# A change to a kernel

A Trainium2 kernel in raw Bass. Each change is traced through the code before it is run; then its result is given, and at the end why.

## The inputs

From the reference program:

~~~python
D_MODEL = 1024
BATCH = 1
SEQ = 1024
DEPTH = 1
DEC_BATCH = 8
DEC_SEQ = 4
PAST_LEN = 512
PAGE_SIZE = 128
HEAD_DIM = 64
MIX_W = D_MODEL
RW_W = MIX_W // 2
ATT_W = MIX_W - RW_W
RW_HEADS = RW_W // HEAD_DIM
ATT_HEADS = ATT_W // HEAD_DIM
IDX_HEADS = 4
IDX_DIM = 64
MAX_TOPK = 256
Q_BLOCK = 128
W_LORA = 64
A_LORA = 64
G_LORA = 128
GN_EPS = 64e-5
LN_EPS = 1e-5
D_FF = 11 * D_MODEL // 4
CONV_W = 3
NUM_BUCKETS = 32
MAX_DISTANCE = 128
DEEPNORM_ALPHA = (2 * DEPTH) ** 0.25
DEEPNORM_BETA = (8 * DEPTH) ** -0.25
SHIFT_COLS = 3 * RW_W + W_LORA + A_LORA + G_LORA
ATT_COLS = 3 * ATT_W + IDX_HEADS * IDX_DIM + IDX_DIM + IDX_HEADS
IN_COLS = SHIFT_COLS + ATT_COLS
kernel_name = 'rwkv7_dsa_hybrid_step'
~~~

The reference program's inputs, by name, type and shape:

~~~text
x_prompt: float32 [1, 1024, 1024]
x_sample: float32 [8, 4, 1024]
cache_k: float32 [1, 40, 128, 8, 64]
cache_v: float32 [1, 40, 128, 8, 64]
cache_kidx: float32 [1, 40, 128, 64]
page_table: int32 [8, 4]
state_wkv: float32 [1, 8, 8, 64, 64]
state_shift: float32 [1, 8, 1, 1792]
state_conv: float32 [1, 8, 2, 2816]
rel_bias: float32 [32, 8]
w_in: float32 [1, 1024, 3652]
shift_mu: float32 [1, 1792]
rw_w0: float32 [1, 512]
rw_w_up: float32 [1, 64, 512]
rw_a0: float32 [1, 512]
rw_a_up: float32 [1, 64, 512]
rw_g_up: float32 [1, 128, 512]
rw_k_k: float32 [1, 512]
rw_k_a: float32 [1, 512]
rw_r_k: float32 [1, 8, 64]
rw_gn_g: float32 [1, 512]
rw_gn_b: float32 [1, 512]
w_out: float32 [1, 1024, 1024]
ln1_g: float32 [1, 1024]
ln1_b: float32 [1, 1024]
ffn_w_up: float32 [1, 1024, 5632]
ffn_conv_w: float32 [1, 3, 2816]
ffn_conv_b: float32 [1, 2816]
ffn_w_down: float32 [1, 2816, 1024]
ln2_g: float32 [1, 1024]
ln2_b: float32 [1, 1024]
~~~

## The kernel

This version passes the check below. Parts that the changes do not touch are left out, as marked.

~~~python
import math
from contextlib import ExitStack
import numpy as np
import concourse.bass as bass
from concourse import mybir
F32 = mybir.dt.float32
F16 = mybir.dt.float16
I32 = mybir.dt.int32
U32 = mybir.dt.uint32
ALU = mybir.AluOpType
ACT = mybir.ActivationFunctionType
AX = mybir.AxisListType
P = 128
DM = 1024
# ... lines 15 to 18 left out
KT = DM // P
D = 64
H = 8
HP = H // 2
# ... lines 23 to 51 left out
G0 = CO0 + 1700
# ... lines 53 to 78 left out
FIRST_ITEM = {12: (("derive", 0),), 22: (("place", 0), ("lmix", 0)), 23: (("lmix", 1), ("lshift", 0)),
              24: (("lshift", 1), ("ltanh", 0), ("scale", 0, 0)), 25: (("ltanh", 1), ("scale", 0, 1), ("shift", 0, 0)),
              26: (("square", 0), ("scale", 0, 2), ("shift", 0, 1)), 27: (("ss", 0), ("ln", 0), ("shift", 0, 2)),
              28: (("norm", 0), ("gate", 0)), 29: (("scan", 0), ("exp", 0, 0), ("exp", 0, 1)), 30: (("km", 0), ("fin", 0, 0)),
              31: (("fin", 0, 1), ("fin", 0, 2))}
# ... lines 84 to 134 left out
            b.add(("index", j, k0, h), "act")
            if (n, h) == WI_STEP:
                b.add(("wi", 0), "act")
        if n in BIAS_STEPS:
            b.add(BIAS_STEPS[n], "act")
    for k in range(2):
        b.add(("sindex", k), "act")
    b.add(("row", SL_V, 0), "act")
    token_rows(SL_V, "act", 1, 0, lambda: [b.add(("sisum", k), "dve") for k in range(2)])
    token_rows(SL_V + 1, "act")
    for s in range(SL_Q, SL_RW + 6):
        cols(s)
    cols(SL_RW + 6, (0,))
    for kind, u in att_order():
        if kind == "col":
            b.add(("col", SL_RW + 6, 1, u), "act")
            b.last_of_slab[SL_RW + 6] = len(b.by) - 1
            continue
        if kind == "rw":
            rw_step_banks(b, *u)
            continue
        if kind[0] == "s":
            sample_banks(b, kind, u)
            continue
        j, hp = UNITS[u]
        if kind == "lg":
            for q in range(1 if j < 4 else 2):
                for h in (2 * hp, 2 * hp + 1):
                    b.add(("lg", j, h, q), "dve")
        if kind == "pt":
            for h in (2 * hp, 2 * hp + 1):
                for q in range(len(blocks4(j))):
                    b.add(("pt", j, h, q), pt_by(j, h, q))
        if kind == "av":
            b.add(("av", j, hp), "dve")
    rw_banks(b)
    late_banks(b, cols, token_rows)
    return b
def sample_banks(b, kind, g):
    if kind == "slogits":
        for k in (1, 0):
            b.add(("slg", g, k), "dve")
    if kind == "sprobs":
        for k in range(2):
            b.add(("spt", g, k), "act")
    if kind == "svalues":
        b.add(("sav", g), "act")
    if kind == "sheads":
        b.add(("sat", g), "act")
NI = 2 * HP
# ... lines 185 to 196 stand in the diff
             (2, "tl", 3): ("zx",), (2, "sm", 1): ("zwt",), (2, "am"): ("zws",), (2, "xi"): ("zy",), (2, "bv"): ("zst",), (2, "lp", 1): ("zcen",),
             (3, "bo"): ("zout",), (2, "gh"): ("zvar",), (2, "exp", 0): ("zrstd",), (3, "lx", 3): ("zfo",), (3, "tl", 1): ("zmxl",)}
RW_DRAIN = (
    ("lp", "b", 3), ("ch", "c", 1), ("rstd", "d"), ("ch", "c", 2), ("lx", "b", 3), ("ch", "c", 3), ("lp", "b", 4), ("ch", "c", 4), ("zg", "d"),
    ("fo", "d", 0), ("fo", "d", 1), ("fo", "d", 2), ("ch", "c", 5), ("lx", "b", 4), ("ch", "c", 6), ("lp", "b", 5), ("mxl", "d"), ("y", "c"),
    ("ch", "c", 7), ("lx", "b", 5), ("cen", "c"), ("wz", "b"), ("var", "c"), ("gh", "b"), ("ry", "b"), ("ch", "b", 0), ("rstd", "c"),
    ("ch", "b", 1), ("split", "", 0), ("ch", "b", 2), ("ch", "b", 3), ("ch", "b", 4), ("ch", "b", 5), ("ch", "b", 6), ("fo", "c", 0), ("fo", "c", 1),
    ("y", "b"), ("split", "", 1), ("zg", "c"), ("fo", "c", 2), ("cen", "b"), ("mxl", "c"), ("ch", "b", 7), ("out", "b", 0), ("var", "b"),
    ("out", "b", 1), ("rstd", "b"), ("zg", "b"), ("out", "b", 2), ("out", "b", 3), ("out", "b", 4), ("fo", "b", 0), ("fo", "b", 1),
    ("fo", "b", 2), ("mxl", "b"))
def rw_order():
    steps = []
    for k in range(1, NI + 1):
        items = {"p": k, "a": k - 1, "b": k - 2, "c": k - 3, "d": k - 4}
        for kind, who, *x in RW_PERIOD:
            if who == "z0":
                if k == 1:
                    steps.append((kind, 0))
                continue
            first = k == 1 and who == "a" and kind in ("fin", "norm", "exp", "km")
            if not 0 <= items[who] < NI or first:
                continue
            steps.append((kind, items[who], *x))
            steps += [(name, 0) for name in RW_SAMPLE.get((k, kind, *x), ())]
    first = [n for n, step in enumerate(RW_PERIOD) if step == RW_DRAIN[0]][0]
    items = {"a": NI, "b": NI - 1, "c": NI - 2, "d": NI - 3}
    for kind, who, *x in RW_PERIOD[:first]:
        if who in ("b", "c", "d"):
            steps.append((kind, items[who], *x))
    for kind, who, *x in RW_DRAIN:
        steps.append((kind, *x) if kind == "split" else (kind, items[who], *x))
    return steps
RW_BANKS = {
    "gate": (("zw", "act"), ("za", "act")), "ss": (("ss", "dve"),), "bo": (("bo", "dve"),), "bv": (("bv", "act"),),
    "am": (("am", 0, "act"), ("am", 1, "act")), "wz": (("wz", 0, "act"), ("wz", 1, "act")),
    "gh": (("gr", 0, "dve"), ("gr", 1, "dve"), ("h", 0, "dve"), ("h", 1, "dve")),
    "ry": (("y0", 0, "act"), ("y0", 1, "act")),
    "y": (("y", "dve"),), "cen": (("cen", "act"),), "var": (("var", "act"),), "zg": (("zg", "dve"),),
    "zgate": (("zzw", "dve"), ("zza", "dve"), ("zzg", "act")), "zsquare": (("zss", "dve"),), "zbo": (("zbo", "dve"),),
    "ztl": (("ztl", "act"),), "zsm": (("zsm", "dve"), ("zam", "dve")), "za2": (("za2", "act"), ("zbv", "act")),
    "zx": (("zx", "dve"),), "zwt": (("zwt", 0, "act"), ("zwt", 1, "act"), ("zz", "act")),
    "zws": (("zws", 0, "dve"), ("zws", 1, "dve")), "zy": (("zys", "act"), ("zyu", 0, "dve"), ("zyu", 1, "dve")),
    "zload": tuple(("zload", c, "act") for c in range(HP)), "zout": tuple(("zout", c, "act") for c in range(HP)),
    "zst": tuple(("zst", c, "dve") for c in range(HP)), "zcen": (("zcen", "act"),), "zvar": (("zvar", "act"),)}
def rw_step_banks(b, kind, i, *x):
    for name, *y, by in RW_BANKS.get(kind, ()):
        b.add((name, i, *y), by)
    if kind == "ch":
        b.add(("ch", i, *x), "dve")
    if kind == "tl":
        b.add(("tl", i, *x), "act")
    if kind == "sm":
        for h in range(2):
            b.add(("sm", i, *x, h), "dve")
    if kind == "lp":
# ... lines 252 to 254 left out
    if kind == "lx":
# ... lines 256 to 361 left out
    before, upto = j < t, j <= t
# ... lines 363 to 380 left out
def step_kernel(nc, i, o):
    ctx = ExitStack()
    with ctx:
# ... lines 384 to 387 left out
        def words(at, *shape):
            n = int(np.prod(shape))
            a = arena[:, at:at + n]
            if len(shape) == 2:
                return a.rearrange("p (a b) -> p a b", b=shape[1])
            if len(shape) == 3:
                return a.rearrange("p (a b c) -> p a b c", b=shape[1], c=shape[2])
            if len(shape) == 4:
                return a.rearrange("p (a b c d) -> p a b c d", b=shape[1], c=shape[2], d=shape[3])
            return a
# ... lines 398 to 405 left out
        MXH = [halves(MX0 + q * half, KT // 2, TOK) for q in range(2)]
        MXL = [halves(MX0 + q * half + half // 2, KT // 2, TOK) for q in range(2)]
# ... lines 408 to 410 left out
        UP0 = G0 + TOK * HSPILL
        HB = [G0 + TOK * h_slot(f) for f in range(FT)]
# ... lines 413 to 422 left out
        TF = [words(G0 + 4 * TH2 * q, 4, TH2) for q in range(3)]
        cursor = [CO0]
        def const(*shape):
            at = cursor[0]
            cursor[0] += int(np.prod(shape))
            assert cursor[0] <= G0
# ... lines 429 to 439 left out
        MU, W0, A0, KKP, KAP, RKP, GNG, GNB = (
# ... lines 441 to 453 left out
        QT = words(G0, HP, TOK)
        KTT = words(G0 + HP * TOK, HP, TOK)
        VT = words(G0 + 2 * HP * TOK, TQ + 1, H * D)
        IX0 = G0 + 2 * HP * TOK + (TQ + 1) * H * D
# ... lines 458 to 469 left out
        XF = words(G0, KT, TOK)
        OHT = words(G0 + KT * TOK, 3 * P)
        OHS = words(G0 + KT * TOK + 3 * P, NT, LS)
        RBI = words(G0 + KT * TOK + 3 * P + NT * LS, NT, H * NT)
        RBW = words(G0 + KT * TOK + 3 * P + NT * LS + NT * H * NT, H, P)
        BST = words(IX0, H, 3 * P)
        assert H * 3 * P <= NIX and KT * TOK + 3 * P + NT * LS + NT * H * NT + H * P <= IX0 - G0
        KIP = words(G0 + HP * TOK, NB // 2, PAST)
        QIB = words(G0 + HP * TOK + NB // 2 * PAST, NB // 2, 2 * NT * IH)
        SRL = words(G0 + HP * TOK + NB // 2 * PAST + P, LS)
# ... lines 480 to 510 left out
        freed = {"act": sem("freed_by_act"), "dve": sem("freed_by_dve")}
# ... lines 512 to 546 left out
        def emptied(eng, name):
            n = plan.number(name)
            eng.wait_ge(freed[plan.by[n]], plan.nth[n])
# ... lines 550 to 554 left out
        wkv_out, wkvs_out, rconsts_in, rawl_in, raw_in, zr_in, s_in, lowrank_in, mx_ready = (sem(n) for n in (
            "wkv_out", "wkvs_out", "rconsts_in", "rawl_in", "raw_in", "zr_in", "s_in", "lowrank_in", "mx_ready"))
# ... lines 557 to 667 left out
            if kind == "sheads" and g == 1:
                dve.wait_ge(aos_hi, 1)
                dve.scalar_tensor_tensor(MXL[1][:, :, T:TOK], AOS, XS, MXH[1][:, :, T:TOK], ALU.mult,
                                         ALU.subtract).then_inc(aos_lo, 1)
        def sample_queries(dve, link):
            dve.wait_ge(slab_lo, SL_OUT)
            link(dve.memset(QBD, 0.0))
            for hp in range(HP):
                for s2 in range(2):
                    s, h = slice(D * s2, D * s2 + D), 2 * hp + s2
                    last = dve.tensor_copy(QBD[s, :, hp, NT * h:NT * h + NT],
                                           QT[s, hp, T:TOK].rearrange("p (b t) -> p b t", t=NT))
            last.then_inc(qbd_ready, 1)
        def page_numbers(sp, r):
            at = [PG * (4 * (r % 2) + q) + g for q in range(4) for g in range(PG)]
            return [sp.value_load(PTB[0:1, n:n + 1], min_val=0, max_val=NPOOL - 1) for n in at]
        def load_pages(sp, r, q, pages):
            for g in range(PG):
                page = pages[PG * q + g]
                dst, cache = (SKB[q][:, g], i["kcache"]) if r < 2 else (SVB[q][:, g], i["vcache"])
                src = cache[bass.ds(page, 1)]
                src = src.rearrange("a p h s -> (a p) h s") if r < 2 else src.rearrange("a p n -> (a p) n")
                sp.dma_start(dst, src).then_inc(pages_in[q], 16)
        cursor = [WR0]
        def region(*shape):
            at = cursor[0]
            cursor[0] += int(np.prod(shape))
            return words(at, *shape)
        KS, RS, THA, SG = (region(HT) for _ in range(4))
        assert cursor[0] == WR0 + SW
        LOR = region(2, UC)
        KRB = region(3, HT)
        ONES2 = region(P)
        DCC = region(HP, 2 * TQ)
        assert cursor[0] <= WR0 + 3 * SW
        RAWL = words(cursor[0], 2, UC + 1)
        LL, E2, TM, TM2, KK = (region(HT) for _ in range(5))
        assert 2 * (UC + 1) <= 5 * HT
        RAW = region(3, HT + 1)
        VS, BE, GA = (region(HT) for _ in range(3))
        EX = region(8, C + 1)
        assert cursor[0] <= CO0
        KM = words(XT0 + 7680, HT)
        RESET = arena[:, XT0 + 7680 + HT:XT0 + 7680 + HT + HT // 2].bitcast(mybir.dt.bfloat16)
        assert 7680 + HT + HT // 2 <= KT * TOK
        WAUP = words(MX0 + half - 2 * TOK // 2, H * D)
        X1E = 5
        cursor[0] = G0 + X1E * DM
        YS, SQ, YC, RSTD, FO, GS, HD, RT = (region(HT) for _ in range(8))
        NORM = [(YS, SQ, YC, RSTD, FO)] * (NI - 1) + [tuple(words(XT0 + HT * n, HT) for n in range(5))]
# ... lines 718 to 724 stand in the diff
        ZTL = region(2, 3, D)
        assert cursor[0] <= END, cursor[0] - END
        SETS = (XT0, SET1)
        SM = [words(a, 8, 4, C) for a in SETS]
        TL = [words(a + 2048, 4, 3, P) for a in SETS]
        AM = [words(a + 3584, 8, C) for a in SETS]
        AL = [[words(a + 4096 + 512 * n, 8, C) for n in range(2)] for a in SETS]
        WZ = [words(a + 4096, 8, P) for a in SETS]
        TI = [words(a + 5120, 4, 2, C) for a in SETS]
        XI = [words(a + 5632, 8, C) for a in SETS]
        PP = [words(a + 6144, 2, 4, C // 2) for a in SETS]
        KB = [words(a + 6656, 8, 2, D) for a in SETS]
        GS3, HD3 = (a.rearrange("p (n i) -> p n i", i=D) for a in (GS, HD))
        RT3 = RT.rearrange("p (k t) -> p k t", t=P)
        cursor[0] = G0
        ZX = region(12, NS)
        ZE1, ZSQ, ZBE, ZGA, ZBON, ZGG, ZY, ZYC, ZRS, ZFO = (region(HP, NS) for _ in range(10))
        ZKR = region(HP, 2, NS)
        ZSM = region(2, 4, NS)
        ZAMS, ZIN, ZA2, ZXI = (region(2, NS) for _ in range(4))
        ZKB = region(2, 2, D)
        ZWT = region(2, 2, NS)
        ZZ = region(2, D)
        assert cursor[0] <= G0 + X1E * DM - 2048
        XZ = words(G0 + X1E * DM - 2048, HP, NB // 2, P)
        ZUE, ZVE = (words(G0 + X1E * DM - 2048 + 1024 * k, 2, NB * D) for k in range(2))
        SZ = words(G0 + X1E * DM, HP, NB * D)
        cursor[0] = SET1
        ZR, ZP = (region(12, NS) for _ in range(2))
        ZA = region(8, NS)
        ZLL, ZE2, ZE3, ZN, ZKK, ZKM = (region(HP, NS) for _ in range(6))
        ZRES = arena[:, cursor[0]:cursor[0] + HP * NS // 2].bitcast(mybir.dt.bfloat16)
        assert cursor[0] + HP * NS // 2 <= SET1 + 7680
        def rcon(name, *shape):
            at, n = RCONST_AT[name]
            a = RC[:, at:at + n]
            return a.rearrange("p (a b) -> p a b", b=shape[1]) if len(shape) == 2 else a
        MSM, ML, EYE2 = rcon("msm"), rcon("ml", 5, C), rcon("eye2")
        CEN, ZMSK, ZAM, EYE32, BSEL = (rcon(n) for n in ("cen", "zmsk", "zam", "eye32", "bsel"))
        BOTH = (slice(0, D), slice(D, P))
        flat = lambda a: a.rearrange("p a b -> p (a b)")
        per_entry = lambda a: a.rearrange("p (b i) -> p b i", i=D)
        kr_pair = lambda i: KRB[:, 0:2 + i % 2:1 + i % 2, :]
        def changed(a, l):
            return a.rearrange("p (n x m) -> p n x m", x=2, m=1 << l)[:, :, 1, :]
        def sampled(a):
            return a[:, T:UC].rearrange("p (b x) -> p b x", x=NT + 1)[:, :, 1:]
        def rw_raw_dma(sp, i):
            c, g = divmod(i, 2)
            for n, t in enumerate((c, 4 + c, 8 + c)):
                if g == 0:
                    sp.dma_start(RAW[:, n, 1:HT + 1], prw[t, :, 0:HT]).then_inc(raw_in, 16)
                else:
                    sp.dma_start(RAW[:, n, :], prw[t, :, HT - 1:T]).then_inc(raw_in, 16)
        def rw_first_sync(sp):
            emptied(sp, ("sat", 1))
            sp.wait_ge(aos_lo, 1)
            sp.wait_ge(outs_done, 16 * outs[0])
            sp.wait_ge(v_out, 32)
            for n in range(2):
                sp.dma_start(RAWL[:, n, 1:T + 1], prw[12 + n, :, 0:T]).then_inc(rawl_in, 16)
                sp.dma_start(RAWL[:, n, T + 1:UC + 1].rearrange("p (b x) -> p b x", x=NT + 1)[:, :, 1:],
                             prw[12 + n, :, T:TOK].rearrange("p (b t) -> p b t", t=NT)).then_inc(rawl_in, 16)
            rw_raw_dma(sp, 0)
            sp.dma_start(WAUP[0:D, :], i["w_up"]).then_inc(lowrank_in, 16)
            sp.dma_start(WAUP[D:P, :], i["a_up"]).then_inc(lowrank_in, 16)
            at, n = RCONST_AT["ones2"]
            sp.dma_start(ONES2, i["rconsts"][:, at:at + n]).then_inc(ones2_in, 16)
            sp.wait_ge(shifted, 3)
            rw_raw_dma(sp, 1)
        def rw_sync(sp, load_slab):
            sp.wait_ge(heads_lo, len(UNITS))
            n = RCONST_AT["msm"][1]
            sp.dma_start(RC[:, 0:n], i["rconsts"][:, 0:n]).then_inc(masks_in, 16)
            sp.dma_start(ZR, prw[0:12, :, T:TOK].rearrange("t p n -> p t n")).then_inc(zr_in, 16)
            sp.dma_start(GUP, i["g_up"]).then_inc(gup_in, 16)
            sp.dma_start(RC[:, n:], i["rconsts"][:, n:]).then_inc(rconsts_in, 16)
            state = lambda a, c, k, h: a[c].rearrange("(b k h o) i j -> k h (o i) b j", b=NB // 2, k=2, h=2)[k, h]
            for c in range(HP):
                for k, h in ((k, h) for k in range(2) for h in range(2)):
                    sp.dma_start(XZ[BOTH[k], c, :, D * h:D * h + D], state(i["wkv"], c, k, h)).then_inc(s_in, 16)
            def resid_tile(t):
                sp.dma_start(X1[:, t, :], i["x"][P * t:P * t + P]).then_inc(resid_in, 16)
            for n in range(2, NI):
                sp.wait_ge(shifted, 3 * n)
                rw_raw_dma(sp, n)
                if n == 3:
                    emptied(sp, ("zout", 0, HP - 1))
                    for c in range(HP):
                        for k, h in ((k, h) for k in range(2) for h in range(2)):
                            sp.dma_start(state(o["wkv_s"], c, k, h), XZ[BOTH[k], c, :, D * h:D * h + D]).then_inc(wkvs_out, 16)
                if n == 4:
                    sp.wait_ge(wkvs_out, 16 * 4 * HP)
                    sp.wait_ge(z_done, 1)
                if 4 <= n < NI:
                    sp.wait_ge(filled, plan.number(("y0", n - 3, 1)) + 1)
                    resid_tile(n - 4)
                if n >= 5 and n % 2 == 1:
                    c = (n - 5) // 2
                    emptied(sp, ("ch", 2 * c + 1, 7))
                    sp.dma_start(o["wkv_p"][c], ST[:, 2 * TQ, :]).then_inc(wkv_out, 16)
            sp.wait_ge(p_done, NI)
            emptied(sp, ("bo", NI - 1))
            sp.wait_ge(filled, plan.number(("y0", NI - 2, 1)) + 1)
            load_slab(SL_OUT)
            emptied(sp, ("x", NI - 1, 1, 1))
            sp.wait_ge(filled, plan.number(("x", NI - 1, 3, 1)) + 1)
            load_slab(SL_OUT + 1)
            emptied(sp, ("x", NI - 1, 2, 1))
            for t in range(NI - 4, X1E):
                resid_tile(t)
            for c in range(2, HP):
                emptied(sp, ("ch", 2 * c + 1, 7))
                sp.dma_start(o["wkv_p"][c], ST[:, 2 * TQ, :]).then_inc(wkv_out, 16)
        def rw_tensor(pe, mm, out_halves):
            low = {"zw": (BOTH[0], 0, WAUP), "za": (BOTH[1], 0, WAUP), "zg": (slice(0, P), 1, GUP)}
            def low_rank(i, name):
                (s, q, up), c = low[name], i // 2
                b = open_bank(pe, (name, i))
                mm(b[:, :], up[s, P * c:P * c + P], LOR[s, q, HT * (i % 2):HT * (i % 2) + HT], True, True).then_inc(filled, 1)
            def gate(i):
                if i == 0:
                    pe.wait_ge(lowrank_in, 32)
                    pe.wait_ge(lor_ready, 2)
                low_rank(i, "zw")
                low_rank(i, "za")
            def channel_sums(name, i, lhs, rhs, n=HT):
                b = open_bank(pe, (name, i))
                mm(b[:, 0:n], lhs, rhs, True, True).then_inc(filled, 1)
            def ss(i):
                if i == 0:
                    pe.wait_ge(ones2_in, 16)
                pe.wait_ge(sq_ready, i + 1)
                channel_sums("ss", i, ONES2, TM)
            def bo(i):
                pe.wait_ge(rk_ready, i + 1)
                channel_sums("bo", i, ONES2, TM)
            def tl(i, blk):
                if blk == 0:
                    pe.wait_ge(p_done, i + 1)
                b = open_bank(pe, ("tl", i, blk))
                for n, a in enumerate((KRB[:, 0, :], VS, BE, GA)):
                    last = nc.tensor.transpose(b[:, P * n:P * n + P], a[:, P * blk:P * blk + P], IDN)
                last.then_inc(filled, 1)
            def score_products(i, bp):
                bs = [open_bank(pe, ("sm", i, bp, h)) for h in range(2)]
                for k in range(2):
                    for m in range(2):
                        t = slice(P * (2 * bp + k) + C * m, P * (2 * bp + k) + C * m + C)
                        for a, c0 in ((BE, 0), (GA, 2 * C)):
                            for h in range(2):
                                last = mm(bs[h][BOTH[m], 4 * C * k + c0:4 * C * k + c0 + 2 * C], a[BOTH[h], t],
                                          kr_pair(i)[BOTH[h], :, t], True, True)
                                if (k, m, c0) == (1, 1, 2 * C):
                                    last.then_inc(filled, 1)
            def am(i):
                bs = [open_bank(pe, ("am", i, h)) for h in range(2)]
                for k in range(4):
                    for m in range(2):
                        t = slice(P * k + C * m, P * k + C * m + C)
                        for h in range(2):
                            last = mm(bs[h][BOTH[m], C * k:C * k + C], KRB[BOTH[h], 0, t], BE[BOTH[h], t], True, True)
# ... lines 887 to 889 left out
            def bv(i):
                sm, tlq = SM[i % 2], TL[i % 2]
                if i == 0:
                    pe.wait_ge(rconsts_in, 16)
                emptied(pe, ("tl", i, 3))
                emptied(pe, ("sm", i, 1, 1))
                b = open_bank(pe, ("bv", i))
                for n, (k, h) in enumerate(units):
                    for s in BOTH:
                        last = mm(b[s, D * n:D * n + D], sm[s, n, 2, :], tlq[s, k, 0, D * h:D * h + D], True, True)
# ... lines 900 to 936 left out
            def wz(i):
                x, kb = XI[i % 2], KB[i % 2]
                emptied(pe, ("bv", i))
# ... lines 940 to 974 left out
            def ry(i):
                w, t, sm = WZ[i % 2], TL[i % 2], SM[i % 2]
                bs = [open_bank(pe, ("y0", i, m)) for m in range(2)]
                for k in range(4):
                    for h in range(2):
                        for m in range(2):
                            mm(bs[m][BOTH[h], C * k:C * k + C], t[BOTH[m], k, 0, D * h:D * h + D], sm[BOTH[m], 4 * h + k, 3, :],
                               True, False)
                    for h in range(2):
                        for m in range(2):
                            last = mm(bs[m][BOTH[h], C * k:C * k + C], w[BOTH[m], 4 * h + k, D:P], sm[BOTH[m], 4 * h + k, 1, :],
# ... lines 986 to 988 left out
            def ch(i, n):
# ... lines 990 to 993 left out
                else:
                    emptied(pe, ("ch", i, n - 1) if n else ("ch", i - 1, 7))
                b = open_bank(pe, ("ch", i, n))
# ... lines 997 to 999 left out
            def y(i):
                emptied(pe, ("gr", i, 1))
                emptied(pe, ("ch", i, 6))
# ... lines 1003 to 1014 left out
            def zg(i):
                low_rank(i, "zg")
# ... lines 1017 to 1021 left out
            def zgate(_):
                pe.wait_ge(gup_in, 16)
                for name in ("zw", "za", "zg"):
# ... lines 1025 to 1152 left out
            steps = {"gate": gate, "ss": ss, "bo": bo, "tl": tl, "sm": score_products, "am": am, "bv": bv, "lp": level_products,
                     "lx": level_update, "wz": wz, "gh": gh, "ry": ry, "ch": ch, "y": y, "cen": cen, "var": var, "zg": zg, "out": out,
                     "zgate": zgate, "zsquare": zsquare, "zbo": zbo, "ztl": ztl, "zsm": zsm, "za2": za2, "zx": zx, "zwt": zwt,
# ... lines 1156 to 1160 left out
        def rw_scalar(act, link, split):
# ... lines 1162 to 1173 left out
            def scale(i, n):
                c = i // 2
                dst, slot, tile = ((KS, 1, 4 + c), (RS, 0, c), (VS, 2, 8 + c))[n]
# ... lines 1177 to 1180 left out
                if n == 2 and i:
                    act.wait_ge(filled, plan.number(("tl", i - 1, 3)) + 1)
                act.activation(dst, RAW[:, slot, 1:HT + 1], ACT.Copy, scale=OMMU[:, tile:tile + 1]).then_inc(scaled, 1)
# ... lines 1184 to 1191 left out
            def square(i):
                act.wait_ge(shifted, 3 * i + 1)
                if i:
                    act.wait_ge(filled, plan.number(("bo", i - 1)) + 1)
# ... lines 1196 to 1203 left out
            def ln(i):
                emptied(act, ("ss", i))
# ... lines 1206 to 1208 left out
            def tl(i, blk):
# ... lines 1210 to 1213 left out
                b = wait_job(act, ("tl", i, blk))
# ... lines 1215 to 1220 left out
            def bv(i):
                b = wait_job(act, ("bv", i))
# ... lines 1223 to 1239 left out
            def cen(i):
                if i:
                    emptied(act, ("zg", i - 1))
# ... lines 1243 to 1251 left out
            def fo(i, n):
                if n < 2:
                    return
                emptied(act, ("zg", i))
                act.activation(MXH[0][:, i // 2, HT * (i % 2):HT * (i % 2) + HT], NORM[i][4], ACT.Copy, scale=XS).then_inc(fo_hi, 1)
            def zgate(_):
# ... lines 1258 to 1314 left out
            steps = {"lmix": lmix, "ltanh": ltanh, "scale": scale, "gate": gate, "square": square, "exp": exp, "ln": ln, "norm": norm, "tl": tl, "am": am, "bv": bv,
                     "lp": level_products, "wz": wz, "ry": ry, "cen": cen, "var": var, "rstd": rstd, "fo": fo,
                     "zgate": zgate, "zexp": zexp, "zln": zln, "split": wsplit, "ztl": ztl, "za2": za2, "zwt": zwt,
                     "zy": zy, "zcen": zcen, "zvar": zvar, "zrstd": zrstd, "zfo": zfo, "zload": zload, "zout": zout}
            def step(kind, *at):
                if kind in steps:
                    steps[kind](*at)
            return step
        def rw_vector(dve, link):
            def derive(_):
                dve.tensor_scalar(OMMU, MU, -1.0, 1.0, ALU.mult, ALU.add)
                dve.tensor_scalar(W0H, W0, 0.5, None, ALU.mult)
                dve.tensor_scalar(A0H, A0, 0.5, None, ALU.mult)
                dve.tensor_scalar(KAPH, KAP, 0.5, None, ALU.mult)
                dve.tensor_scalar(OMKAH, KAP, -0.5, 1.0, ALU.mult, ALU.add)
                dve.memset(GNEPS, GN_EPS).then_inc(derived_ready, 1)
                link(dve.memset(RESET, 1.0))
                link(dve.memset(RESET[:, 0:HT:C], 0.0))
            def place(_):
                dve.wait_ge(rawl_in, 64)
                dve.memset(EX[:, :, 0:1], 1.0)
                for n in range(2):
                    dve.memset(RAWL[:, n, 0:1], 0.0)
                    last = dve.tensor_copy(RAWL[:, n, T + 1:UC + 1:NT + 1], SSH[:, 12 + n, :])
                last.then_inc(state_placed, 1)
            def lshift(n):
                r = RAWL[:, n, :]
                dve.wait_ge(state_placed, 1)
                dve.wait_ge(lor_scaled, n + 1)
                dve.scalar_tensor_tensor(LOR[:, n, :], r[:, 0:UC], MU[:, 12 + n:13 + n], LOR[:, n, :], ALU.mult,
                                         ALU.add).then_inc(lor_shifted, 1)
            def ltanh(n):
                if n == 1:
                    dve.wait_ge(lor_tanh, 1)
                    dve.tensor_scalar(LOR[:, 1, :], LOR[:, 1, :], 0.5, 0.5, ALU.mult, ALU.add).then_inc(lor_ready, 1)
            def shift(i, n):
                c = i // 2
                dst, slot, tile = ((KS, 1, 4 + c), (RS, 0, c), (VS, 2, 8 + c))[n]
                if n == 0 and i % 2 == 0:
                    link(dve.memset(RAW[:, :, 0:1], 0.0))
                dve.wait_ge(scaled, 3 * i + n + 1)
                dve.scalar_tensor_tensor(dst, RAW[:, slot, 0:HT], MU[:, tile:tile + 1], dst, ALU.mult, ALU.add).then_inc(shifted, 1)
            def ss(i):
                b = wait_job(dve, ("ss", i))
                dve.tensor_scalar(TM2, b[:, :], 1e-24, None, ALU.max).then_inc(freed["dve"], 1)
            def scan(i):
                dve.wait_ge(gates_ready, i + 1)
                dve.tensor_tensor_scan(LL, RESET, SG, 0.0, ALU.mult, ALU.add).then_inc(ll_ready, 1)
            def km(i):
                c = slice(i // 2, i // 2 + 1)
                emptied(dve, ("za", i))
                dve.wait_ge(shifted, 3 * i + 3)
                link(dve.tensor_scalar(KM, THA, KAPH[:, c], OMKAH[:, c], ALU.mult, ALU.add))
                link(dve.tensor_tensor(KM, KM, KS, ALU.mult))
# ... lines 1369 to 1375 stand in the diff
                v3 = lambda a: a.rearrange("p (n t) -> p n t", t=C)
                if n == 0:
                    dve.wait_ge(norm_ready, i + 1)
                    dve.wait_ge(exp_ready, i + 1)
                    if i:
                        dve.wait_ge(filled, plan.number(("am", i - 1, 1)) + 1)
                    dve.scalar_tensor_tensor(KK, KS, KKP[:, c:c + 1], TM2, ALU.mult, ALU.mult)
                    link(dve.tensor_tensor(GA, KM, E2, ALU.mult))
                if n == 1:
                    if i >= 2:
                        emptied(dve, ("gr", i - 2, 1))
                    dve.scalar_tensor_tensor(BE, THA, 1.0, KK, ALU.add, ALU.mult)
                    link(dve.tensor_tensor(v3(KRB[:, 1 + i % 2, :]), v3(RS), e1, ALU.mult))
                if n == 2:
                    dve.tensor_tensor(v3(KRB[:, 0, :]), v3(KK), e3, ALU.mult)
                    dve.tensor_copy(DCC[:, c, 8 * g:8 * g + 8], EX[:, :, C])
                    dve.scalar_tensor_tensor(BE, BE, 0.5, E2, ALU.mult, ALU.mult).then_inc(p_done, 1)
            def score_products(i, bp):
                if (i, bp) == (0, 0):
                    dve.wait_ge(masks_in, 16)
                for h in range(2):
                    b = wait_job(dve, ("sm", i, bp, h))
                    u = 4 * h + 2 * bp
                    dve.tensor_tensor(SM[i % 2][:, u:u + 2, :, :].rearrange("p u a b -> p u (a b)"),
                                      b.rearrange("p (u n) -> p u n", u=2), bc(MSM, 2), ALU.mult).then_inc(freed["dve"], 1)
            def xi(i):
                x = XI[i % 2]
                if i == 0:
                    dve.wait_ge(rconsts_in, 16)
                emptied(dve, ("sm", i, 1, 1))
                dve.tensor_tensor(x, bc(EYE2, 8), SM[i % 2][:, :, 0, :], ALU.add).then_inc(xi_ready, 1)
            def level_update(i, l):
                m = 1 << l
                if l == 1:
                    dve.wait_ge(xi_ready, i + 1)
                for e in range(2):
                    own = XI[i % 2][:, e:8:2, :].rearrange("p w (n x m) -> p w n x m", x=2, m=m)[:, :, :, 1, :]
                    b = wait_job(dve, ("x", i, l, e))
                    new = b[:, 0:4 * 32].rearrange("p (w n m) -> p w n m", w=4, m=m)
                    dve.tensor_tensor(own, own, new, ALU.subtract).then_inc(freed["dve"], 1)
            def gh(i):
                c, g = divmod(i, 2)
                r0 = KRB[:, 1 + i % 2, :].rearrange("p (k t) -> p k t", t=P)
                for m in range(2):
                    b = wait_job(dve, ("gr", i, m)).rearrange("p (k x) -> p k x", x=2 * C)
                    dve.tensor_tensor(GS3[:, m:8:2], b[:, :, C:2 * C], bc(EYE2, 4), ALU.add)
                    dve.tensor_tensor(RT3[:, :, C * m:C * m + C], b[:, :, 0:C], r0[:, :, C * m:C * m + C],
                                      ALU.add).then_inc(freed["dve"], 1)
                if i:
                    emptied(dve, ("ch", i - 1, 7))
                for m in range(2):
                    b = wait_job(dve, ("h", i, m))
                    dve.tensor_tensor(HD3[:, m:8:2], b[:, 0:256].rearrange("p (a b) -> p a b", b=D),
                                      bcl(DCC[:, c, 8 * g + m:8 * g + 8:2], D), ALU.mult).then_inc(freed["dve"], 1)
                if g == 0:
                    dve.memset(ST[:, 0, :], 0.0).then_inc(st0_ready, 1)
            def ch(i, n):
                c, g = divmod(i, 2)
                if n == 0:
                    emptied(dve, ("h", i, 1))
                if (g, n) == (1, 7) and c:
                    dve.wait_ge(wkv_out, 16 * c)
                b = wait_job(dve, ("ch", i, n))
                dve.scalar_tensor_tensor(ST[:, 8 * g + n + 1, :], b[:, 0:D], DCC[:, c, 8 * g + n:8 * g + n + 1], HD3[:, n, :], ALU.mult,
                                         ALU.add).then_inc(freed["dve"], 1)
            def y(i):
                emptied(dve, ("y0", i, 1))
                if i == 0:
                    emptied(dve, ("zout", 0, HP - 1))
                b = wait_job(dve, ("y", i))
                dve.tensor_tensor(NORM[i][0], b[:, :], Y0.rearrange("p a b c -> p (a b c)"), ALU.add).then_inc(freed["dve"], 1)
            def fo(i, n):
                c = slice(i // 2, i // 2 + 1)
                _, _, YC, RSTD, FO = NORM[i]
                if n == 0:
# ... lines 1451 to 1457 stand in the diff
            def mxl(i):
                t = slice(HT * (i % 2), HT * (i % 2) + HT)
                if i == 4:
                    dve.wait_ge(filled, plan.number(("za", NI - 1)) + 1)
                dve.wait_ge(fo_hi, i + 1)
                link(dve.scalar_tensor_tensor(MXL[0][:, i // 2, t], NORM[i][4], XS, MXH[0][:, i // 2, t], ALU.mult, ALU.subtract))
            wide = lambda a: bcl(a, NS)
            ZR4, ZP4 = (a.rearrange("p t (b x) -> p t b x", x=NT) for a in (ZR, ZP))
            RZ, KZ, VZ = ZX[:, 0:4], ZX[:, 4:8], ZX[:, 8:12]
            def zshift(_):
                link(dve.memset(ZRES, 1.0))
                link(dve.memset(ZRES[:, 0:HP * NS:NT], 0.0))
                dve.wait_ge(zr_in, 16)
                for k in range(1, NT):
                    dve.tensor_copy(ZP4[:, :, :, k], ZR4[:, :, :, k - 1])
                link(dve.tensor_copy(ZP4[:, :, :, 0], SSH[:, 0:12, :]))
                link(dve.tensor_tensor(ZP, ZP, ZR, ALU.subtract))
                link(dve.tensor_tensor(ZP, ZP, wide(MU[:, 0:12]), ALU.mult))
                link(dve.tensor_tensor(ZX, ZP, ZR, ALU.add))
            def zgate(_):
                b = wait_job(dve, ("zzw", 0))
                dve.tensor_tensor(ZA[:, 0:4], b[:, 0:P].rearrange("p (c t) -> p c t", t=NS), wide(W0), ALU.add).then_inc(freed["dve"], 1)
                b = wait_job(dve, ("zza", 0))
                dve.tensor_tensor(ZA[:, 4:8], b[:, 0:P].rearrange("p (c t) -> p c t", t=NS), wide(A0), ALU.add).then_inc(freed["dve"], 1)
            def zscan(_):
                dve.wait_ge(zg_ready, 1)
                link(dve.tensor_tensor_scan(flat(ZLL), ZRES, flat(ZA[:, 0:4]), 0.0, ALU.mult, ALU.add))
                dve.tensor_tensor(ZE3, ZLL, ZA[:, 0:4], ALU.subtract).then_inc(zll_ready, 1)
                link(dve.tensor_tensor(ZKK, KZ, wide(KKP), ALU.mult))
                dve.tensor_tensor(ZSQ, ZKK, ZKK, ALU.mult).then_inc(zsq_ready, 1)
            def zsquare(_):
                b = wait_job(dve, ("zss", 0))
                dve.tensor_scalar(flat(ZN), b[:, 0:P], 1e-24, None, ALU.max).then_inc(freed["dve"], 1)
            def zkm(_):
                link(dve.tensor_tensor(ZKM, ZA[:, 4:8], wide(KAP), ALU.mult))
                link(dve.tensor_tensor(ZKM, ZKM, wide(OMKA), ALU.add))
                dve.tensor_tensor(ZSQ, RZ, wide(RKP), ALU.mult)
                link(dve.tensor_tensor(ZKM, ZKM, KZ, ALU.mult))
                dve.tensor_tensor(ZSQ, ZSQ, ZKM, ALU.mult).then_inc(zrk_ready, 1)
            def zbo(_):
                b = wait_job(dve, ("zbo", 0))
                dve.tensor_tensor(ZBON, b[:, 0:P].rearrange("p (c t) -> p c t", t=NS), VZ, ALU.mult).then_inc(freed["dve"], 1)
            def zfin(_):
                dve.wait_ge(zexp_ready, 1)
                link(dve.tensor_tensor(ZKK, ZKK, ZN, ALU.mult))
                link(dve.tensor_tensor(ZBE, ZKK, ZA[:, 4:8], ALU.mult))
                dve.tensor_tensor(ZKR[:, :, 0, :], ZKK, ZE3, ALU.mult)
                dve.tensor_tensor(ZKR[:, :, 1, :], RZ, ZE1, ALU.mult)
                dve.tensor_tensor(ZBE, ZBE, ZE2, ALU.mult)
                dve.tensor_tensor(ZGA, ZKM, ZE2, ALU.mult).then_inc(zp_done, 1)
# ... lines 1508 to 1544 left out
            def zfo(_):
                dve.wait_ge(zr_ready, 1)
                link(dve.tensor_tensor(ZFO, ZYC, ZRS, ALU.mult))
                link(dve.tensor_tensor(ZFO, ZFO, wide(GNG), ALU.mult))
# ... lines 1549 to 1555 left out
            steps = {"derive": derive, "place": place, "lshift": lshift, "ltanh": ltanh, "shift": shift, "ss": ss, "scan": scan, "km": km, "bon": bon, "fin": fin, "sm": score_products, "xi": xi,
                     "lx": level_update, "gh": gh, "ch": ch, "y": y, "fo": fo, "mxl": mxl, "zshift": zshift, "zgate": zgate,
# ... lines 1558 to 1563 left out
        def rw_gpsimd(pool, split):
# ... lines 1565 to 1579 left out
            def wsplit(n):
                if n == 1:
                    emptied(pool, ("y", NI - 1))
# ... lines 1583 to 1588 left out
            steps = {"am": am, "lp": level_products, "split": wsplit, "zwt": zwt}
# ... lines 1590 to 1593 left out
        X1 = words(G0, TQ + 1, DM)
        LN1P = words(G0 + (TQ + 1) * DM, 2, DM)
        PARTO = words(G0 + (TQ + 3) * DM, 2, SLAB)
# ... lines 1597 to 1606 left out
        Y2 = words(XT0, TQ, DM)
        Y2S = words(UB0, DM)
        LN2P = words(UB0 + DM, 2, DM)
        PARTD = words(UB0 + 3 * DM, 2, SLAB)
        assert (TQ + 3) * DM + 2 * SLAB <= UB0 - G0 and 3 * DM + 2 * SLAB <= 4 * UPW
        assert UB0 + 4 * UPW + 2 * TOK + FT * 2 * (NB + 1) + 24 <= END and (HSPILL - 8) * TOK <= UB0 - UP0
        x1d = nc.dram_tensor("x1d", [TOK, DM], F32, kind="Internal").ap()
# ... lines 1614 to 1635 left out
        def late_sync(sp, load_slab):
            emptied(sp, ("ch", NI - 1, 7))
            sp.dma_start(X1[:, X1E:TQ, :], i["x"][P * X1E:T].rearrange("(t p) n -> p t n", p=P)).then_inc(resid_in, 16)
            sp.dma_start(X1[0:NS, TQ, :], i["x"][T:TOK]).then_inc(resid_in, 16)
            load_slab(SL_OUT + 2)
            sp.dma_start(LN1P.rearrange("p a b -> p (a b)"), i["ln1"].broadcast_to([P, 2 * DM])).then_inc(ln1_in, 16)
# ... lines 1642 to 1667 left out
            sp.dma_start(LN2P.rearrange("p a b -> p (a b)"), i["ln2"].broadcast_to([P, 2 * DM])).then_inc(ln2_in, 16)
# ... lines 1669 to 1676 left out
        def late_tensor(pe, mm, rows, cols, sample_part, sample_sum, token_rows, out_halves):
            pe.wait_ge(mx_ready, 1)
            mxl, mxh = (lambda k: MXL[k // 4][:, k % 4]), (lambda k: MXH[k // 4][:, k % 4])
            out_halves(SL_OUT, range(0, 4), range(OUT_EARLY))
            token_rows(SL_OUT, mxl, mxh, PARTO[:, 0, :], OUT_EARLY)
            rows(SL_OUT + 1, mxl, mxh, ts=(0,))
            token_rows(SL_OUT + 1, mxl, mxh, PARTO[:, 1, :])
            for kind, t in ln1_order():
                if kind == "part":
                    sample_part(SL_OUT + 2, mxl, mxh)
                    sample_part(SL_OUT + 3, mxl, mxh)
# ... lines 1688 to 1696 left out
                if kind == "row":
                    rows(SL_OUT + 2, mxl, mxh, ts=(t,))
                    rows(SL_OUT + 3, mxl, mxh, ts=(t,))
# ... lines 1700 to 1922 left out
        def layer_norm(dve, link, x, done, par):
            tn = x.shape[0]
            dve.bn_stats(LNS[0:tn, 0:6], x[:, 0:DM // 2])
            link(dve.bn_stats(LNS[0:tn, 6:12], x[:, DM // 2:DM]))
# ... lines 1927 to 1932 left out
        def late_vector(dve, link):
            dve.wait_ge(resid_in, 16 * X1E)
# ... lines 1935 to 1944 left out
            for n, first in ((0, OUT_EARLY), (1, 1)):
# ... lines 1946 to 1948 left out
                dve.wait_ge(resid_in, 16 * (X1E + 2))
# ... lines 1950 to 2123 left out
            dve.wait_ge(resid_in, 16 * (X1E + 4))
# ... lines 2125 to 2454 left out
            def link(ins):
                chain[0] += 1
                ins.then_inc(act_chain, 1)
                act.wait_ge(act_chain, chain[0])
# ... lines 2459 to 2586 left out
            def link(ins):
                chain[0] += 1
                ins.then_inc(dve_chain, 1)
                dve.wait_ge(dve_chain, chain[0])
# ... lines 2591 to 2817 left out
def lay_out(v):
    w = {k: np.asarray(a) for k, a in v.items()}
    x = np.concatenate([w["x_prompt"][0], w["x_sample"].reshape(NS, DM)])
# ... lines 2821 to 2869 left out
OUTS = {"kt": (P, HP, TOK), "kit": (D, TOK), "v": (TOK, H * D), "prw": (RWT, P, TOK), "wkv_p": (HP, P, D), "wkv_s": (HP, P, 8, D),
        "y": (TOK, DM), "conv": (P, FT, 2 * (NB + 1))}
def assemble(got):
# ... lines 2873 to 2877 left out
    out = (got["y"][None, :T], got["y"][T:].reshape(NB, NT, DM),
# ... lines 2879 to 2896 left out
~~~

## The check

Each version is built for the chip and then run in the instruction-level simulator with its race detector on. The run must end, and the outputs must be finite and agree with the reference within bounds. A version can fail by a data race, a semaphore race, a deadlock, NaN or inf, wrong values, a read of memory that it has not written, or a refusal by the build. The simulator fills memory that was never written with NaN and refuses most reads of bytes that still belong to an earlier tile.

## Change 1, to the kernel above

~~~diff
--- before.py
+++ after.py
@@ -185,12 +185,11 @@
 HT = T // 2
 RW_PERIOD = (
     ("exp", "a", 1), ("lp", "b", 3), ("norm", "a"), ("km", "a"), ("ch", "c", 1), ("rstd", "d"), ("lx", "b", 3), ("fin", "a", 0),
-    ("ch", "c", 2), ("lp", "b", 4), ("zg", "d"), ("bo", "a"), ("fin", "a", 1), ("fin", "a", 2),
-    ("fo", "d", 0), ("fo", "d", 1), ("fo", "d", 2), ("bon", "a"), ("scale", "p", 0), ("ch", "c", 3),
-    ("tl", "a", 0), ("tl", "a", 1), ("lx", "b", 4), ("shift", "p", 0), ("mxl", "d"), ("scale", "p", 1), ("ch", "c", 4), ("tl", "a", 2),
-    ("tl", "a", 3), ("lp", "b", 5), ("shift", "p", 1), ("sm", "a", 0), ("ch", "c", 5), ("zshift", "z0"), ("sm", "a", 1), ("lx", "b", 5),
+    ("ch", "c", 2), ("lp", "b", 4), ("bo", "a"), ("fin", "a", 1), ("fin", "a", 2), ("bon", "a"), ("scale", "p", 0), ("ch", "c", 3),
+    ("tl", "a", 0), ("tl", "a", 1), ("lx", "b", 4), ("shift", "p", 0), ("scale", "p", 1), ("ch", "c", 4), ("tl", "a", 2),
+    ("tl", "a", 3), ("zg", "d"), ("lp", "b", 5), ("shift", "p", 1), ("fo", "d", 0), ("fo", "d", 1), ("fo", "d", 2), ("sm", "a", 0), ("ch", "c", 5), ("zshift", "z0"), ("sm", "a", 1), ("lx", "b", 5),
     ("am", "a"), ("scale", "p", 2), ("shift", "p", 2), ("gate", "p"), ("ch", "c", 6), ("wz", "b"), ("xi", "a"), ("square", "p"),
-    ("zgate", "z0"), ("bv", "a"), ("y", "c"), ("ch", "c", 7), ("lp", "a", 1), ("ss", "p"),
+    ("zgate", "z0"), ("bv", "a"), ("mxl", "d"), ("y", "c"), ("ch", "c", 7), ("lp", "a", 1), ("ss", "p"),
     ("ln", "p"), ("cen", "c"), ("lx", "a", 1), ("zscan", "z0"), ("scan", "p"), ("gh", "b"), ("var", "c"),
     ("lp", "a", 2), ("zsquare", "z0"), ("zln", "z0"), ("exp", "p", 0), ("ry", "b"), ("ch", "b", 0), ("lx", "a", 2), ("zkm", "z0"))
 RW_SAMPLE = {(2, "lp", 3): ("zexp", "zbo"), (2, "lx", 3): ("zfin",), (2, "bo"): ("ztl",), (2, "bon"): ("zsm",), (2, "fin", 2): ("zload",), (2, "tl", 1): ("za2",),
@@ -718,7 +717,9 @@
         SET1 = cursor[0]
         cursor[0] += 7680
         ST = region(2 * TQ + 1, D)
-        BON = region(3, HT)
+        BON3 = region(3, HT)
+        fourth = [words(G0 + (X1E - 1) * DM, HT), KM]
+        BON = [BON3[:, i % 4, :] if i % 4 < 3 else fourth[i // 4] for i in range(NI)]
         Y0 = region(4, 2, C)
         RC = region(N_RCONST)
         GUP = region(H * D)
@@ -1369,7 +1370,9 @@
                 dve.scalar_tensor_tensor(TM, RS, RKP[:, c], KM, ALU.mult, ALU.mult).then_inc(rk_ready, 1)
             def bon(i):
                 b = wait_job(dve, ("bo", i))
-                dve.tensor_tensor(BON[:, i % 3, :], b[:, :], VS, ALU.mult).then_inc(freed["dve"], 1)
+                if i == 3:
+                    dve.wait_ge(wkvs_out, 16 * 4 * HP)
+                dve.tensor_tensor(BON[i], b[:, :], VS, ALU.mult).then_inc(freed["dve"], 1)
             def fin(i, n):
                 c, g = divmod(i, 2)
                 e1, e3 = EX[:, :, 1:C + 1], EX[:, :, 0:C]
@@ -1451,7 +1454,7 @@
                     dve.wait_ge(rstd_ready, i + 1)
                     link(dve.tensor_tensor(FO, YC, RSTD, ALU.mult))
                 if n == 1:
-                    link(dve.scalar_tensor_tensor(FO, FO, GNG[:, c], BON[:, i % 3, :], ALU.mult, ALU.add))
+                    link(dve.scalar_tensor_tensor(FO, FO, GNG[:, c], BON[i], ALU.mult, ALU.add))
                 if n == 2:
                     b = wait_job(dve, ("zg", i))
                     dve.scalar_tensor_tensor(FO, FO, GNB[:, c], b[:, :], ALU.add, ALU.mult).then_inc(freed["dve"], 1)
~~~

### Trace

1. The hunks in order.
 - Hunk 1 (`RW_PERIOD`): `("zg","d")` and the three `("fo","d",n)` move from before `bon a` to after `tl a 3`. `mxl d` moves to just before `y c`. This renumbers the PSUM banks in `plan` and shifts the `filled` and `freed` counts.
 - Hunk 2: `BON` becomes a list of eight [P, 512] views. Items 3 and 7 get `words(G0 + (X1E - 1) * DM, HT)` and `KM`.
 - Hunk 3: `bon(3)` waits for `wkvs_out` at 16 * 4 * HP = 256 and writes `BON[i]`.
 - Hunk 4: `fo(i, 1)` reads `BON[i]`.

2. Lifetime of a BON slot. NI = 8, and in period k, `a` is k-1 and `d` is k-4. So `bon(i)` runs in period i+1 and `fo(i,1)` in period i+4.
 - In the new order `bon(k-1)` precedes `fo(k-4,1)`, so four items are live at once. Three slots would fail: `bon(3)` would overwrite item 0 in period 4.
 - New table: 0, 1, 2 in BON3; 3 in fourth[0]; 4, 5, 6 in BON3 slots 0, 1, 2; 7 in KM. `bon(4)` (period 5) follows `fo(0,1)` (period 4) on the same in-order VectorE queue, and `fo(0,1)` is linked. `bon(6)` in period 7 follows `fo(2,1)` in period 6. No slot is reused early.
 - Shapes agree: each view is 512 words, as is `b[:, :]`. `i // 4` gives 0 for 3 and 1 for 7.

3. Which bytes are fourth[0]? Words G0+4096 to G0+4608. `XZ` starts at G0+3072 and has 512 words per c, so this is XZ's c = 2. It is also the first half of `ZVE` and of X1 tile 4. Does `bon(3)` overwrite sample state still needed?
 - `zout` hangs on (3, "bo"), in period 3. Sync at n == 3 does `emptied(sp, ("zout", 0, HP - 1))`, then 4 * 4 = 16 DMAs out of XZ, each adding 16 to `wkvs_out`: 256.
 - `dve.wait_ge(wkvs_out, 16 * 4 * HP)` is met only when all have fully completed. By the Trainium skill's DMA page, the full increment is the proof that a transfer is done, and here the wait is for the whole total, so partial completions of several DMAs cannot meet it early. The bodies that use ZVE are left out, but it shares words with XZ, which zout must already own for its result to be sound. The other sample regions end at 384 + 1280 + 256 + 256 + 256 + 256 + 128 + 128 = 2944 words, below 3072.

4. Can this added wait hang? Sync at n = 3 needs `shifted` >= 9, meaning items 0 to 2, whose shifts are in period 2 at the latest. It issues RAW for item 3, then needs zout, freed by ScalarE in period 3. `bon(3)` is in period 4. Nothing in that chain needs a VectorE step at or after `bon(3)`, so the wait is met. `wkvs_out` has no other incrementer in the printed lines, and both waits are for the total.

5. Who writes fourth[0] before `fo(3,1)` in period 7? `resid_tile(n - 4)` for n = 4..7 writes tiles 0 to 3, up to G0+4096 exclusive. Tile 4 comes from `for t in range(NI - 4, X1E)`, after `emptied(sp, ("x", NI - 1, 2, 1))`. That bank is freed in `lx a 2` of period 8, after period 7's linked `fo(3,1)` on VectorE. The DMA write is therefore ordered after the read. YS and its neighbours begin at G0+5120.

6. KM as BON[7]. In period 8 the order is `km`, `fin 0`, `bo`, `fin 1`, `fin 2`, `bon`. KM's readers are the `TM` product with `rk_ready` and `GA = KM * E2`, the latter linked. TM precedes GA in the queue, so both are complete before `bon(7)`. No `km(8)` exists: period k stops at NI.
 - Address: XT0+7680 to XT0+8192. Set 0 ends at 6656 + 1024 = 7680; NORM[7] uses XT0 to XT0+2560; RESET begins after KM. `Y2` covers KM but belongs to the second layer-norm part, which depends on the mixed output, hence on `mxl(7)`. The pool `wsplit` body and slab addresses are left out and cannot be checked against KM.

7. The freed counts depend on VectorE freeing banks in plan order. Is zg still freed in turn? Between `zg` and `fo 2` stand `lp b 5` and `shift p 1`. The shift opens no bank. `lp` has handlers on ScalarE and pool, none on VectorE, while `x` banks belong to `lx`. `sm a 0`, freed by VectorE, is after `fo 2`. Formerly zg, then bo, were freed in that order; now `bo` is followed by `bon` with only `fin` between, and zg comes later. The zout banks added after `bo` in period 3 are "act". Counts stay aligned.

8. Bank and queue deadlock: zg is held only over `lp b 5`. ScalarE's `fo(i,2)` does `emptied(act, ("zg", i))`; VectorE reaches its own `fo 2` after `shift p 1`, whose `scale p 1` is earlier on ScalarE. `scale p 2` follows `fo` on ScalarE and `shift p 2` follows on VectorE. No cycle in these. The count of lp banks is left out, though the stretch contains that step alone.

9. Later `fo` and shared NORM tiles. `cen c` overwrites YC and does `emptied(act, ("zg", i - 1))`: for k = 5, cen(2) waits on zg(1), freed by fo(1,2) earlier in period 5. `rstd(i)` follows `cen(i)` on ScalarE, so RSTD of the previous item has been read. YS, rewritten by `y c`, is not read by fo. Next, FO: `mxl(i)` reads it later in the same period, before next period's `fo(i+1,0)`, and it waits `fo_hi` so ScalarE's read is done too.
 - `mxl(4)` in period 8 waits on za(7), opened at `gate p` in period 7: met. MXL's overlap with WAUP stays guarded.

10. Drain: `RW_DRAIN[0]` is `("lp","b",3)`, still index 1 of the period, and the prefix `exp a` is skipped. Item 4's zg, fo and mxl run in period 8; the drain takes items 5, 6, 7. None is lost or doubled. The `RW_SAMPLE` keys name no zg, fo or mxl, and d is negative before period 4, so the sample order does not alter.

11. Weighing: the riskiest new access is `bon(3)` writing into XZ while the state is being stored. It is closed by `dve.wait_ge(wkvs_out, 16 * 4 * HP)`, and its other end by the wait on ("x", 7, 2, 1) before tile 4. The remaining doubt is KM's longer life against unprinted late writers. The printed lines show no fault, so the forecast is that the version passes.

Verdict before the run: it passes the check (chance of passing: 88 in 100).

### Result

The version passed the check. It also gave the right result on a Trainium2 chip.

## Why change 1 passed

A near version deadlocked:

~~~text
DeadlockException: Deadlock detected!
simulate(): machine quiescent with 53 timeline(s) still parked — deadlock:
  core 0 I-1213: parked on SemWait { wait: SyncWait { sync_type: semaphore, id: 121, ant_name: Some("freed_by_dve"), wait_mode: sem_ge_imm, wait_value: Some(425), wait_reg: None }, receive_overhead_ns: 0 }
  core 0 I-18716: parked on SemWait { wait: SyncWait { sync_type: semaphore, id: 121, ant_name: Some("freed_by_dve"), wait_mode: sem_ge_imm, wait_value: Some(425), wait_reg: None }, receive_overhead_ns: 8 }
[cut]
~~~

From that version to this one:

~~~diff
--- before.py
+++ after.py
@@ -719,5 +719,6 @@
         ST = region(2 * TQ + 1, D)
         BON3 = region(3, HT)
-        BON = [(BON3[:, 0, :], BON3[:, 1, :], BON3[:, 2, :], words(G0 + (X1E - 1) * DM, HT))[i % 4] for i in range(NI)]
+        fourth = [words(G0 + (X1E - 1) * DM, HT), KM]
+        BON = [BON3[:, i % 4, :] if i % 4 < 3 else fourth[i // 4] for i in range(NI)]
         Y0 = region(4, 2, C)
         RC = region(N_RCONST)
@@ -832,5 +833,4 @@
             load_slab(SL_OUT + 1)
             emptied(sp, ("x", NI - 1, 2, 1))
-            emptied(sp, ("zg", NI - 1))
             for t in range(NI - 4, X1E):
                 resid_tile(t)
~~~

Hunk 1 puts `bon(k-1)` ahead of `fo(k-4,1)`, so four items are live and a fourth slot is needed. Item 3 borrows words G0+4096 to G0+4608. `dve.wait_ge(wkvs_out, 16 * 4 * HP)` (256, all 16 stores) protects the state there. X1 tile 4 arrives only after `emptied(sp, ("x", NI - 1, 2, 1))`, in period 8, while `fo(3,1)` is in period 7.

Item 7 is the delicate one: its `fo` is near the end of the drain. It takes `KM` through `fourth[i // 4]`, and no later `km` rewrites that.

The near version put item 7 in the tile 4 words too, so sync needed `emptied(sp, ("zg", NI - 1))` before the tile, which also placed it ahead of `for c in range(2, HP)`. That loop stores c = 2. But `ch(7,7)` on VectorE first does `dve.wait_ge(wkv_out, 16 * c)`, 48, and only c = 0 and 1 (32) are stored earlier. In `RW_DRAIN`, `("ch", "b", 7)` precedes `("zg", "b")` and `("fo", "b", 2)`, which frees zg. Sync waits for zg, VectorE for sync. The message's parked waits on `freed_by_dve` for 425 are likely that sync wait or others behind the stopped VectorE; it names no pair. The rule comes from the code: no wait may precede the store its own releaser needs before it releases.

The trace in hindsight. The forecast was right. Steps 2, 5 and 6 decided it: slot lifetimes, tile 4 after `fo(3,1)`, and `KM` dead by `bon(7)`. The trace did not look at the `wkv_out` chain; for hangs it tested the added `wkvs_out` wait in step 4, the zg bank and queue order in step 8 and the wait of `mxl(4)` on za(7) in step 9. Step 6 left `wsplit` and slab addresses open, step 8 the lp bank count, and step 3 the bodies that use ZVE. Those lines are left out; the passing run settles them for the simulator, and the separate chip run gave the right result. Step 9 relied on the left-out body of `cen` for its overwrite of YC.

To carry over. When a reordering lengthens a buffer's life and it borrows other storage, check the last item's slot as well, and check that any wait added to protect it does not stand before a transfer that the releasing engine must see first.
